# A change to a kernel

A Trainium2 kernel in Tile. Each change is traced through the code before it is run; then its result is given, and at the end why.

## The inputs

From the reference program:

~~~python
D_MODEL = 1024
BATCH = 1
SEQ = 256
DEPTH = 2
HEAD_DIM = 64
N_MOBA_HEADS = 8
N_FOX_HEADS = 8
N_ATTN_HEADS = N_MOBA_HEADS + N_FOX_HEADS
ATTN_WIDTH = N_ATTN_HEADS * HEAD_DIM
ROPE_DIMS = HEAD_DIM // 4
ROPE_THETA = 500000.0
MOBA_BLOCK = 256
MOBA_TOPK = 3
MOBA_QCHUNK = 64
FOX_QBLOCK = 128
FOX_BIAS_MEAN = 2.0
D_RNN = 1280
N_RNN_BLOCKS = 10
RNN_BLOCK_W = D_RNN // N_RNN_BLOCKS
CONV_WIDTH = 4
RG_C = 8.0
D_FF = 2816
N_EXPERTS = 8
TOP_K = 2
D_EXPERT = 3584
MOE_BLOCK = 256
N_EVEN_LAYERS = (DEPTH + 1) // 2
N_ODD_LAYERS = DEPTH // 2
NORM_EPS = 1e-6
kernel_name = "hybrid_moba_fox_rglru_moe"
~~~

The reference program's inputs, by name, type and shape:

~~~text
x: float32 [1, 256, 1024]
c: float32 [1, 1024]
w_ada: float32 [2, 1024, 6144]
b_ada: float32 [2, 6144]
norm_g: float32 [2, 4, 1024]
attn_w_in: float32 [1, 1024, 3080]
fox_b_f: float32 [1, 8]
attn_w_out: float32 [1, 1024, 1024]
ffn_w_gate: float32 [1, 1024, 2816]
ffn_w_up: float32 [1, 1024, 2816]
ffn_w_down: float32 [1, 2816, 1024]
lru_w_in: float32 [1, 1024, 2560]
lru_conv_w: float32 [1, 4, 1280]
lru_conv_b: float32 [1, 1280]
lru_w_a: float32 [1, 10, 128, 128]
lru_b_a: float32 [1, 1280]
lru_w_x: float32 [1, 10, 128, 128]
lru_b_x: float32 [1, 1280]
lru_lambda: float32 [1, 1280]
lru_w_out: float32 [1, 1280, 1024]
moe_w_router: float32 [1, 1024, 8]
moe_b_router: float32 [1, 8]
moe_w_gate: float32 [1, 8, 1024, 3584]
moe_w_up: float32 [1, 8, 1024, 3584]
moe_w_down: float32 [1, 8, 3584, 1024]
~~~

## The kernel

This version passes the check below. Parts that the changes do not touch are left out, as marked.

~~~python
from contextlib import ExitStack
import concourse.bass as bass
import concourse.tile as tile
from concourse.bass import ds
from concourse import mybir
from concourse._compat import with_exitstack
F32 = mybir.dt.float32
F32R = mybir.dt.float32r
BF16 = mybir.dt.bfloat16
U32 = mybir.dt.uint32
I32 = mybir.dt.int32
AF = mybir.ActivationFunctionType
ALU = mybir.AluOpType
AX = mybir.AxisListType
PSUM = bass.MemoryType.PSUM
P = 128
D = 1024
S = 256
KT = 8
EPS = 1e-6
NEG = -1.0e30
N_RNN = 10
N_EXP = 8
N_CH = 7
SUB = 1024
WARM = [14, 4, 2]
NRAW = 5
NHL = 8
NHL0 = 6
LENT = 30
PRE = (7, 6, 1)
LENT0 = 12
ONV = (2, 4, 6)
SM_SPEC = [
    ("ada_b", 96), ("norm_g", 64), ("conv_w", 40), ("conv_b", 10), ("rb_a", 10), ("rb_x", 10),
    ("lam", 10), ("router", 64), ("router_b", 8), ("wf", 64), ("bf", 1),
    ("ident", 128), ("mask", 256), ("utri", 128), ("iota", 128),
    ("iota8", 8), ("caps", 8), ("fold", 64),
]
SM = {}
_o = 0
for _n, _w in SM_SPEC:
    SM[_n] = (_o, _w)
    _o += _w
SM_COLS = _o
CAPS = [256, 128, 128, 64, 64, 64, 64]
def phases(chunks):
    out, prev = [], None
    for u, c in chunks:
        out += [(u, c, 0), (u, c, 1)]
        if prev:
            out.append((*prev, 2))
        prev = (u, c)
    return out + [(*prev, 2)]
def moe_phases():
    chunks = [(4 + k // N_CH, k % N_CH) for k in range(4 * N_CH)]
    out = phases([(u, c) for u in (0, 2, 3) for c in range(N_CH)] + chunks)
    for c in range(N_CH):
        k = 3 * c
        spots = [(*chunks[k], 1), (*chunks[k], 2), (*chunks[k + 1], 2)]
        for w in range(3):
            out.insert(out.index(spots[w]) + 1, (1, c, w))
    return out
MOE_PHASES = moe_phases()
def dense_plan():
    def ada(layer, s):
        return [("ada", layer, s, j) for j in range(KT)]
    def mix(main, fill):
        out, nf = [], len(fill) // 2
        nm = len(main) // 2
        done = 0
        for i in range(nm):
            out += main[2 * i:2 * i + 2]
            want = min(nf, -(-(i + 1) * nf * 6 // (nm * 5)))
            while done < want:
                out += fill[2 * done:2 * done + 2]
                done += 1
        return out + fill[2 * done:]
# ... lines 79 to 107 left out
def trunk_kernel(ctx, tc, xin, cbc, sm_d, at_d, wd, wm, out, stage=9):
    nc = tc.nc
    ctx.enter_context(tc.manual_schedule())
    V, A, T, G, SY = nc.vector, nc.scalar, nc.tensor, nc.gpsimd, nc.sync
    const = ctx.enter_context(tc.tile_pool(name="const", bufs=1))
    raws = ctx.enter_context(tc.tile_pool(name="raws", bufs=NRAW))
    hl = ctx.enter_context(tc.tile_pool(name="hl", bufs=1))
    tmp = ctx.enter_context(tc.tile_pool(name="tmp", bufs=2))
    ps = ctx.enter_context(tc.tile_pool(name="ps", bufs=1, space=PSUM))
    def bank(tag, bufs=1, dt=F32, shape=(P, 512)):
        return ps.tile(list(shape), dt, name=tag, tag=tag, bufs=bufs)
    def wbank():
        return bank("B", 4)
    x = const.tile([P, 2, D], F32, name="x")
    sm = const.tile([P, SM_COLS], F32, name="sm")
    pd = ExitStack()
    poolD = pd.enter_context(tc.tile_pool(name="poolD", bufs=1))
    cond = poolD.tile([P, D], F32, name="cond")
    modc = const.tile([P, 96], F32, name="modc")
    mhalf = const.tile([P, 2], F32, name="mhalf")
    G.memset(mhalf, -0.5)
    def C(name):
        o, w = SM[name]
        return sm[:, o:o + w]
    ident = C("ident")
    class Stream:
        def __init__(s, pages, kinds):
            s.pages, s.kinds = pages, kinds
            s.dma_at = 0
            s.at = 0
            s.raw = {}
            s.ready = []
            s.held = s.live = 0
            s.spare, s.cap, s.act = [], NHL0, True
            s.free, s.used = list(range(NHL)), []
        def load(s):
            while s.dma_at < len(s.pages):
                if s.live < NRAW:
                    make = None
                    tiles = [raws.tile([P, 2 * SUB], F32, name="raw")]
                    s.live += 1
                elif s.spare:
                    make = s.spare.pop(0)
                    tiles = make[0]()
                else:
                    return
                src = s.pages[s.dma_at]()
                src = src if len(src.shape) == 2 else src.rearrange("a p c -> p (a c)")
                w = 2 * SUB // len(tiles)
                subs = [t[:, o:o + SUB] for t in tiles for o in range(0, w, SUB)]
                s.dma_at += 1
                if s.dma_at == len(s.pages):
                    tiles, w = subs, SUB
                for i, t in enumerate(tiles):
                    SY.dma_start(t, src[:, i * w:(i + 1) * w])
                s.raw[s.dma_at - 1] = make, subs
        def step(s):
# ... lines 165 to 169 left out
            if s.at % 2 == 0:
                if make is None:
                    s.live -= 1
                elif s.at < make[1]:
                    s.spare.append(make)
                elif len(make) > 2:
                    make[3].append(make[2])
# ... lines 177 to 181 left out
            elif kind[0] != "pad":
# ... lines 183 to 185 left out
                n = 2 if s.at == len(s.kinds) else 1
                for i in range(0, SUB, SUB // n):
                    q = slice(i, i + SUB // n)
                    split(hi[:, q], lo[:, q], src[:, q], s.act)
                s.ready.append((hi, lo, kind))
        def pair(s, i, dt=F32, names=("raw", "raw")):
            return [hl.tile([P, SUB], dt, name=n, tag=f"{t}{i}") for n, t in zip(names, ("whi", "wlo"))]
        def lend_pair(s, last, then=None):
            i = s.free.pop()
            s.spare.append((lambda: s.pair(i), last, i, s.free if then is None else then))
        def release(s, n):
            s.held -= n
            s.free += s.used[:n]
            del s.used[:n]
        def fill(s, cap=None, ada=2):
            cap = s.cap if cap is None else cap
            s.load()
            while s.at < len(s.kinds):
                k = s.kinds[s.at][0]
                if k in ("ada", "pad"):
                    if ada <= 0:
                        break
                    ada -= 1
                elif len(s.ready) + s.held >= cap or not s.free:
                    break
                s.step()
            s.load()
        def next(s, want=None):
            while not s.ready:
                s.step()
            hi, lo, kind = s.ready.pop(0)
            assert want is None or kind[0] == want, (kind, want)
            s.held += 1
            return hi, lo, kind
        def done(s, n=1, ada=2):
            s.release(n)
            s.fill(ada=ada)
    plan = dense_plan()
    n_dense = wd.shape[0]
    assert n_dense == len(plan) // 2
    pages = [lambda i=i: wd[i] for i in range(n_dense)]
    kinds = list(plan)
    regs = {}
    def ranked(r, i):
        def get():
            if r not in regs:
                regs[r] = SY.value_load(regs["perm"][0:1, r:r + 1], min_val=0, max_val=N_EXP - 1)
            return wm[ds(regs[r], 1), i]
        return get
    if stage >= 4:
        for u, c, w in MOE_PHASES:
            for h in range(2):
                i = c * 6 + w * 2 + h
                pages.append((lambda i=i: wm[0:1, i]) if u == 0 else ranked(u - 1, i))
                kinds += [("gud"[w],)] * 2
    ws = Stream(pages, kinds)
    def mods(layer, which):
        o = layer * 48 + which * 8
        return modc[:, o:o + 8], C("ada_b")[:, o:o + 8]
    def norm_g(layer, i):
        o = (layer * 4 + i) * 8
        return C("norm_g")[:, o:o + 8]
    def pre_mod(layer, sc, sh, gi, ab=None, c=slice(0, 8)):
        a, b = ab or [const.tile([P, 8], F32, name=n, bufs=1) for n in ("modA", "modB")]
        m, bias = mods(layer, sc)
        V.scalar_tensor_tensor(a[:, c], m[:, c], 1.0, bias[:, c], op0=ALU.add, op1=ALU.add)
        V.tensor_tensor(a[:, c], a[:, c], norm_g(layer, gi)[:, c], op=ALU.mult)
        m, bias = mods(layer, sh)
        V.tensor_tensor(b[:, c], m[:, c], bias[:, c], op=ALU.add)
        return a, b
    rows = {}
    gcol = {}
    def gate_cols(layer, which, gi):
        g = gcol["g"] = tmp.tile([P, 8], F32, name="gcol", bufs=1)
        m, bias = mods(layer, which)
        V.tensor_tensor(g, m, bias, op=ALU.add)
        V.tensor_tensor(g, g, norm_g(layer, gi), op=ALU.mult)
    def gate_steps(pool, tag):
        g = gcol["g"]
        grow = rows["g"] = pool.tile([P, D], F32, name="grow", tag=tag, bufs=1)
        for h in range(2):
            b = wbank()
            for k in range(4):
                T.matmul(b[:, k * P:(k + 1) * P], g[:, h * 4 + k:h * 4 + k + 1].to_broadcast([P, P]),
                         ident, start=True, stop=True)
                yield
            A.activation(grow[:, h * 512:(h + 1) * 512], b, AF.Copy)
    def gate_rows():
        for _ in gate_steps(const, "grow"):
            pass
    def rstd(parts):
        v = tmp.tile([P, 1], F32, name="var", bufs=4)
        V.scalar_tensor_tensor(v, parts[:, 0:1], EPS, parts[:, 1:2], op0=ALU.add, op1=ALU.add)
        r = tmp.tile([P, 1], F32, name="rstd", bufs=4)
        G.tensor_tensor(r, v, mhalf[:, 0:1], op=ALU.pow)
        return r
    def sumsq(src_halves):
        parts = tmp.tile([P, 2], F32, name="parts", bufs=4)
        for h in range(2):
            sq = tmp.tile([P, 512], BF16, name="sq", bufs=1)
            A.activation(sq, src_halves[h], AF.Square, scale=1.0 / 32, accum_out=parts[:, h:h + 1])
        return parts
    def new_xs():
        return const.tile([P, 2, D], F32, name="xs", tag="xs", bufs=1)
    def pre_norm(tt, xs):
        r = rstd(sumsq([x[:, tt, :512], x[:, tt, 512:]]))
        for h in range(2):
            c = slice(h * 512, (h + 1) * 512)
            V.tensor_scalar(xs[:, tt, c], x[:, tt, c], r, None, op0=ALU.mult)
        return r
    def post_norm(tt, y):
        r = rstd(sumsq(y))
        yg = tmp.tile([P, D], F32, name="yg", bufs=1)
        for h in range(2):
            V.tensor_tensor(yg[:, h * 512:(h + 1) * 512], y[h], rows["g"][:, h * 512:(h + 1) * 512],
                            op=ALU.mult)
        for h in range(2):
            c = slice(h * 512, (h + 1) * 512)
            V.scalar_tensor_tensor(x[:, tt, c], yg[:, c], r, x[:, tt, c], op0=ALU.mult, op1=ALU.add)
    def transposes(xs, tt, banks):
        for k in range(KT):
            T.transpose(banks[k // 2][:, (k % 2) * 256 + tt * P:(k % 2) * 256 + (tt + 1) * P],
                        xs[:, tt, k * P:(k + 1) * P], ident)
    def split(hi, lo, v32, act=False):
        if act:
            A.activation(hi, v32, AF.Copy)
        else:
            V.tensor_copy(hi, v32)
        V.tensor_tensor(lo, v32, hi.bitcast(F32), op=ALU.subtract)
    def new_hT():
        return [const.tile([P, KT, S], F32R, name=n, tag=n, bufs=1) for n in ("hThi", "hTlo")]
    def make_hT(banks, a, b, pool, hT, ks=range(KT), act=False):
        for k in ks:
            v32 = pool.tile([P, S], F32, name="v32", bufs=2)
            A.activation(v32, banks[k // 2][:, (k % 2) * 256:(k % 2) * 256 + 256], AF.Identity,
                         scale=a[:, k:k + 1], bias=b[:, k:k + 1])
            split(hT[0][:, k], hT[1][:, k], v32, act)
        return hT
    def mm3(o, lh, ll, rh, rl, start, stop):
        T.matmul(o, lh, rh, start=start, stop=False)
        T.matmul(o, lh, rl, start=False, stop=False)
        T.matmul(o, ll, rh, start=False, stop=stop)
    def wstat(o, w, hi, lo):
        wh, wl, _ = w
        for k in range(KT):
            c = slice(k * P, (k + 1) * P)
            mm3(o, wh[:, c], wl[:, c], hi[:, k], lo[:, k], k == 0, k == KT - 1)
    def y_banks():
        return [[bank("y0"), bank("y1")], [bank("t", 2), bank("t", 2)]]
    def down(Y, tt, yh, yl, w, start, stop):
        for h in range(2):
            c = slice(h * 512, (h + 1) * 512)
            mm3(Y[tt][h], yh, yl, w[0][:, c], w[1][:, c], start, stop)
    def warm(b, w, n):
        for _ in range(n):
            T.matmul(b, w[:, :P], w[:, :512], start=True, stop=True)
    def finish(Y, last, nxt):
# ... lines 343 to 347 left out
        for tt in range(2):
            post_norm(tt, Y[tt])
        if not nxt:
            return None, None
        rs = []
# ... lines 353 to 358 left out
    def store():
        SY.dma_start(out.rearrange("(t p) d -> p t d", p=P), x)
    pa = ExitStack()
    poolA = pa.enter_context(tc.tile_pool(name="poolA", bufs=1))
    qk, qk32 = {}, {}
    for j in range(2, 8):
        for kind in "qk":
            qk[kind, j] = [poolA.tile([P, S], F32R, name=f"{kind}{n}{j}") for n in ("hi", "lo")]
    vhi = poolA.tile([P, 2, D], F32R, name="vhi")
    vlo = poolA.tile([P, 2, D], F32R, name="vlo")
    id8 = poolA.tile([8, 8], F32R, name="id8")
    c8h = poolA.tile([8, S], F32R, name="c8h")
    c8l = poolA.tile([8, S], F32R, name="c8l")
    pb = ExitStack()
    poolH = pb.enter_context(tc.tile_pool(name="poolH", bufs=1))
    at = poolH.tile([P, 640], F32, name="at")
# ... lines 375 to 415 left out
    wf_hi = poolH.tile([P, 64], F32R, name="wf_hi")
    wf_lo = poolH.tile([P, 64], F32R, name="wf_lo")
    split(wf_hi, wf_lo, C("wf"))
    V.tensor_copy(id8, ident[:8, :8])
    def rope(kind, j):
        q32 = qk32.pop((kind, j))
        rb = wbank()
        T.matmul(rb[:, :S], rot, q32, start=True, stop=True)
        t2 = poolH.tile([P, S], F32, name="rt2", bufs=2)
        V.tensor_tensor(t2, rb[:, :S], sinT, op=ALU.mult)
        G.tensor_tensor(q32, q32, cosT, op=ALU.mult)
        V.tensor_tensor(q32, t2, q32, op=ALU.add)
        split(*qk[kind, j], q32, True)
    s8 = const.tile([P, N_RNN], F32, name="s8")
    s4 = const.tile([P, N_RNN], F32, name="s4")
    def forget():
# ... lines 432 to 435 left out
        z, za, ones8 = [poolH.tile([8, S], F32, name=n) for n in ("fz", "fza", "ones8")]
        e1, e2, e3, msk = [poolH.tile([P, N_RNN], F32, name=n) for n in ("e1", "e2", "e3", "msk")]
# ... lines 438 to 469 left out
    qk01 = const.tile([P, 8, S], F32R, name="qk01", tag="xs", bufs=1)
    for n in range(4):
        qk["qk"[n % 2], n // 2] = qk01[:, 2 * n], qk01[:, 2 * n + 1]
    QA = [0, 0, 1, 1, 1, 0, 1, 1, 1, 2, 2, 1, 1, 1, 1, 1]
    QB = [2, 0, 1, 1, 2, 2, 3, 1, 3, 1]
    QC = [0, 2, 1, 1, 1, 2, 0, 2, 0, 1]
    pend, fox = None, forget()
    for i in range(16):
# ... lines 478 to 481 left out
        if j < 4:
            qk32[kind, j] = poolH.tile([P, S], F32, name="qk32", tag="v32", bufs=2)
# ... lines 484 to 494 left out
    poolB = pb.enter_context(tc.tile_pool(name="poolB", bufs=1))
    mask = C("mask")
    pts = []
    pt4 = const.tile([P, 4, 512], F32R, name="pt4", tag="hThi", bufs=1)
    pr4 = const.tile([P, 4, 384], F32, name="pr4", tag="hTlo", bufs=1)
    for i in range(2):
        ph, pl = pt4[:, 2 * i], pt4[:, 2 * i + 1]
        V.memset(ph[:, 384:512].bitcast(F32), 0.0)
        V.memset(pl[:, 384:512].bitcast(F32), 0.0)
        pts.append((ph, pl))
    def scores(p):
        (qh, ql), (kh, kl) = qk["q", p], qk["k", p]
        mx = poolB.tile([P, 4], F32, name="mx", bufs=2)
        res = []
        for hh in range(2):
# ... lines 510 to 528 left out
    def exps(res, mx):
        sums = poolB.tile([P, 4], F32, name="sums", bufs=2)
        for hh in range(2):
            for tt in range(2):
                c = slice(0, P) if tt == 0 else slice(P, 384)
                j = hh * 2 + tt
                A.activation(res[hh][:, c], res[hh][:, c], AF.Exp, scale=0.125, bias=mx[:, j:j + 1],
                             accum_out=sums[:, j:j + 1])
        return sums
    def norms(res, sums):
        for hh in range(2):
            for tt in range(2):
                c = slice(0, P) if tt == 0 else slice(P, 384)
                r = sums[:, hh * 2 + tt:hh * 2 + tt + 1]
                A.activation(res[hh][:, c], res[hh][:, c], AF.Copy, scale=r)
    def turn(p, res):
        for hh in range(2):
            pr = res[hh]
            b = wbank()
            T.transpose(b[:, 0:P], pr[:, P:2 * P], ident)
            T.transpose(b[:, P:2 * P], pr[:, 0:P], ident)
            T.transpose(b[:, 2 * P:3 * P], pr[:, 2 * P:3 * P], ident)
            ph, pl = pts[hh]
            A.activation(ph[:, :384], b[:, :384], AF.Copy)
            V.tensor_tensor(pl[:, :384], b[:, :384], ph[:, :384].bitcast(F32), op=ALU.subtract)
    def heads_out(p):
        b = wbank()
        c = slice(p * P, p * P + P)
        for hh in range(2):
            ph, pl = pts[hh]
            for kt in range(2):
                t = slice(kt * 256, kt * 256 + 256)
                mm3(b[:, hh * 256:hh * 256 + 256], vhi[:, kt, c], vlo[:, kt, c], ph[:, t], pl[:, t],
                    kt == 0, kt == 1)
        oh = poolB.tile([P, S], F32R, name="oh", bufs=2)
        ol = poolB.tile([P, S], F32R, name="ol", bufs=2)
        for hh in range(2):
# ... lines 566 to 568 left out
        for hh in range(2):
# ... lines 570 to 573 left out
    Y = y_banks()
    def o_of(t):
        return lambda tt: t[:, (1 - tt) * P:(2 - tt) * P]
    probs, outs = {}, {}
    for p in range(10):
# ... lines 579 to 614 left out
    poolH = pa.enter_context(tc.tile_pool(name="poolF", bufs=1))
# ... lines 616 to 618 left out
    Y = y_banks()
    for c in range(6):
# ... lines 621 to 627 left out
        for j in range(n):
            w = ws.next("fu")
            wstat(bs[j][:, S:], w, hi, lo)
            sg = poolH.tile([P, S], F32, name="sg", bufs=2)
            A.activation(sg, bs[j][:, :S], AF.Silu)
            a32 = poolH.tile([P, S], F32, name="a32", bufs=2)
            V.tensor_tensor(a32, sg, bs[j][:, S:], op=ALU.mult)
            ah = poolH.tile([P, S], F32R, name="ah", bufs=5)
            al = poolH.tile([P, S], F32R, name="al", bufs=5)
# ... lines 637 to 639 left out
        def part(t):
            return lambda tt: t[:, tt * P:(tt + 1) * P]
        if c == 2:
            gate_cols(0, 5, 3)
# ... lines 644 to 661 left out
    pa.close()
    def lend(make, last):
        ws.spare.append((make, len(plan) + 2 * last))
    def spare(tag, w=2 * SUB, pool=None, bufs=1):
        return (pool or poolM).tile([P, w], F32, name="raw", tag=tag, bufs=bufs)
    pa = ExitStack()
    poolR = pa.enter_context(tc.tile_pool(name="poolR", bufs=1))
    conv = poolR.tile([P, N_RNN, S], F32, name="conv")
    rg, aa = [[poolR.tile([P, 5, S], F32, name=f"{t}{g}", tag=f"{t}{g}") for g in range(2)]
# ... lines 671 to 673 left out
    ge = poolR.tile([P, N_RNN, S], F32, name="ge")
    cw, cb_ = C("conv_w"), C("conv_b")
    axw = []
    def conv_step(n, b):
        u = b[:, :S]
        cv = conv[:, n]
        A.activation(cv, u, AF.Identity, scale=cw[:, 30 + n:31 + n], bias=cb_[:, n:n + 1])
        for j in (2, 1, 0):
            sft = 3 - j
            V.scalar_tensor_tensor(cv[:, sft:], u[:, :S - sft], cw[:, j * 10 + n:j * 10 + n + 1], cv[:, sft:],
                                   op0=ALU.mult, op1=ALU.add)
    chl = {}
    def conv_split(n):
        ch = poolR.tile([P, S], F32R, name="ch", bufs=2)
        cl = poolR.tile([P, S], F32R, name="cl", bufs=2)
        split(ch, cl, conv[:, n], True)
        chl[n] = ch, cl
    def gates_mm(n):
        w = axw[n // 4]
        b = wbank()
        ch, cl = chl.pop(n)
        for g in range(2):
            c = slice((n % 4) * 256 + g * P, (n % 4) * 256 + g * P + P)
            mm3(b[:, g * S:(g + 1) * S], w[0][:, c], w[1][:, c], ch, cl, True, True)
        return b
    def gates_act(n, b):
        A.activation(rg[n // 5][:, n % 5], b[:, :S], AF.Sigmoid, bias=C("rb_a")[:, n:n + 1])
        ig = poolR.tile([P, S], F32, name="ig", bufs=2)
        A.activation(ig, b[:, S:], AF.Sigmoid, bias=C("rb_x")[:, n:n + 1])
        V.tensor_tensor(conv[:, n], conv[:, n], ig, op=ALU.mult)
        if n in (3, 7, 9):
            ws.done()
    ys = {}
    def recur(g):
        r, a_, c = rg[g], aa[g], conv[:, 5 * g:5 * g + 5]
        A.activation(r, r, AF.Sqrt)
        V.scalar_tensor_tensor(r, a_, 1.0, r, op0=ALU.add, op1=ALU.mult)
        V.tensor_tensor(r, r, c, op=ALU.mult)
        V.memset(a_[:, :, 0:1], 0.0)
        V.tensor_tensor_scan(*[t.rearrange("p n s -> p (n s)") for t in (c, a_, r)], 0.0,
                             op0=ALU.mult, op1=ALU.add)
    def gated(a, z):
        g = a // 5
        if a % 5 == 0:
            ys[g] = [poolR.tile([P, 5, S], F32R, name="y", tag=f"{t}{g}") for t in ("rg", "aa")]
        V.tensor_tensor(conv[:, a:z], conv[:, a:z], ge[:, a:z], op=ALU.mult)
        split(*[t[:, a - 5 * g:z - 5 * g] for t in ys[g]], conv[:, a:z], True)
    def exp_tanh(f, dst, scale, g):
        for i in range(5):
            n = 5 * g + i
            A.activation(dst[g][:, i], rg[g][:, i], f, scale=scale[:, n:n + 1])
    def gelu(n):
        A.activation(ge[:, n:n + 2], gbk.pop(n).rearrange("p (a b) -> p a b", a=2), AF.Gelu_apprx_tanh)
    beside = {
        2: [lambda: exp_tanh(AF.Exp, aa, s8, 0)],
        3: [lambda: exp_tanh(AF.Exp, aa, s8, 1), lambda: gate_cols(1, 2, 1)],
        4: [lambda: exp_tanh(AF.Tanh, rg, s4, 0)],
        5: [lambda: exp_tanh(AF.Tanh, rg, s4, 1), lambda: recur(0)],
        6: [lambda: gelu(0), lambda: gelu(2), lambda: gated(0, 4)],
        7: [lambda: recur(1), lambda: gelu(4), lambda: gated(4, 5)],
        8: [lambda: gelu(6), lambda: gated(5, 8)],
        9: [lambda: gelu(8)],
    }
    gbk = {}
    for n in range(2 * N_RNN):
# ... lines 739 to 754 left out
            conv_split(n - 1)
        if n < N_RNN:
            conv_step(n, b)
        if 2 <= n < N_RNN + 2:
            gates_act(n - 2, gb)
        if n < N_RNN:
            ws.done()
        else:
            for f in beside.get(m, []):
                f()
            ws.act = m not in ONV
            ws.done(ada=4)
    ws.act = True
    if stage > 3:
        lend(lambda: [spare("hThi", pool=const)], 90)
        lend(lambda: [spare("hTlo", pool=const)], 90)
        for _ in range(2):
            ws.lend_pair(len(plan) + 2 * LENT)
    gated(8, 10)
    Y = y_banks()
    last = []
    for n in range(N_RNN):
        ws.cap = 5
        w = ws.next("lo")
        yh, yl = [t[:, n % 5] for t in ys[n // 5]]
        def part(t):
            return lambda tt: t[:, tt * P:(tt + 1) * P]
        if n < 8:
            for tt in range(2):
                down(Y, tt, part(yh)(tt), part(yl)(tt), w, n == 0, False)
# ... lines 785 to 792 left out
    def router(tt, banks):
        t = slice(tt * P, (tt + 1) * P)
        if not tt:
            rsb["h"] = poolR.tile([P, KT, S], F32, name="h32", tag="ge")
# ... lines 797 to 807 left out
    if stage > 3:
        for tt in range(2):
            router(tt, banks)
    if stage == 3:
        store()
        pa.close()
        pd.close()
        return
    pa.close()
    pd.close()
    pa = ExitStack()
    poolM = pa.enter_context(tc.tile_pool(name="poolM", bufs=1))
    xsp = [poolM.tile([P, 2, D], F32R, name=n, tag=n) for n in ("xhi", "xlo")]
    lend(lambda: [spare(t, SUB, bufs=2) for t in ("xTh", "xTl")], 12)
    lend(lambda: [spare("grow", SUB, const), spare("half", SUB)], 100)
    lend(lambda: [spare("xs", 2 * SUB, const)], 20)
    place = []
    ws.lend_pair(len(plan) + 2 * LENT0, place)
    ws.load()
    p1 = poolM.tile([P, 2, 8], F32, name="p1")
    wt = poolM.tile([P, 2, 8], F32, name="wt")
    iota, iota8 = C("iota"), C("iota8")
    lT = poolM.tile([8, S], F32, name="lT", tag="PT", bufs=4)
    A.activation(lT, lb[:8, 256:], AF.Copy)
    for tt in range(2):
        T.matmul(lb[:, tt * 8:tt * 8 + 8], lT[:, tt * P:(tt + 1) * P], ident[:8, :8], start=True, stop=True)
    def tokens_lo(tt):
        V.scalar_tensor_tensor(xsp[1][:, tt], x[:, tt], rx[tt], xsp[0][:, tt].bitcast(F32),
                               op0=ALU.mult, op1=ALU.subtract)
    for tt in range(2):
        A.activation(xsp[0][:, tt], x[:, tt], AF.Copy, scale=rx[tt])
    lg = poolM.tile([P, 2, 8], F32, name="lg")
    m8 = poolM.tile([P, 2, 8], F32, name="m8")
    ix = poolM.tile([P, 2, 8], U32, name="ix")
    ixf = poolM.tile([P, 2, 8], F32, name="ixf")
    g2 = poolM.tile([P, 2, 2], F32, name="g2")
    oh0 = poolM.tile([P, 2, 8], F32, name="oh0")
    sel = poolM.tile([P, 2, 8], BF16, name="sel")
    utri = poolM.tile([P, P], BF16, name="utri")
    one = poolM.tile([P, 1], BF16, name="one")
# ... lines 848 to 872 left out
    def column(t, e):
        return lambda tt: t[:, tt, e:e + 1]
    def gather(items, cols, units, new_bank=lambda: bank("t", 2), taken={}):
        pp = poolM.tile([P, 2, 256], F32R, name="pp", tag="pp", bufs=1)
        o = 0
        offs = []
        for col, n, base in items:
            offs.append(o)
            V.scalar_tensor_tensor(pp[:, :, o:o + n], iota[:, :n].unsqueeze(1).to_broadcast([P, 2, n]),
                                   float(base), col(slice(0, 2)).to_broadcast([P, 2, n]), op0=ALU.add,
                                   op1=ALU.is_equal)
            o += n
        assert o == 256
        res = []
        for i in cols:
            if items[i][1] == 64:
                if len(res) % 2 == 0:
                    xc2 = const.tile([P, 2, KT, P], F32R, name="xTc", tag="hTlo" if res else "hThi", bufs=1)
                xc = xc2[:, len(res) % 2]
                res.append((xc[:, :, 0:64], xc[:, :, 64:128], xc))
            else:
                if i in taken:
                    xh, xl = [t.rearrange("p (k s) -> p k s", k=KT) for t in taken[i]]
                else:
                    xh = poolM.tile([P, KT, P], F32R, name="xTh", bufs=2)
                    xl = poolM.tile([P, KT, P], F32R, name="xTl", bufs=2)
                res.append((xh, xl, None))
        for i in range(3):
            yield
        for k in range(KT):
            if k % 2 == 0:
                b = new_bank()
            c = slice(k * P, (k + 1) * P)
            ob = b[:, (k % 2) * 256:(k % 2) * 256 + 256]
            for tt in range(2):
                T.matmul(ob, xsp[0][:, tt, c], pp[:, tt], start=tt == 0, stop=False)
                T.matmul(ob, xsp[1][:, tt, c], pp[:, tt], start=False, stop=tt == 1)
            if k % 2 == 0:
                continue
            first = offs[cols[0]]
            n = offs[cols[-1]] + items[cols[-1]][1] - first
            v = poolM.tile([P, 2 * S], F32, name="vg", tag="v32", bufs=1)
            v = v.rearrange("p (a q s) -> p a q s", q=2, s=n)[:, (k // 2) % (256 // n)]
            for q in range(2):
                j = k - 1 + q
                A.activation(v[:, q], b[:, q * 256 + first:q * 256 + first + n], AF.Identity,
                             scale=ma[:, j:j + 1], bias=mb[:, j:j + 1])
            kk = slice(k - 1, k + 1)
            for r, i in zip(res, cols):
                o = offs[i] - first
                split(r[0][:, kk], r[1][:, kk], v[:, :, o:o + items[i][1]], True)
            yield
            yield
        for r, u in zip(res, units):
            u.x.append(r)
    def mm2(o, both, rh, rl, start, stop):
        if not stop:
            T.matmul(o, both, rh, start=start, stop=False)
        T.matmul(o[:64], both[:, :64], rl, start=False, stop=False)
        if stop:
            T.matmul(o, both, rh, start=False, stop=True)
    hc2 = []
    def packed_hT():
        if not hc2:
            t = const.tile([P, 2, 4, P], F32R, name="hTc", tag="grow", bufs=1)
            hc2.extend([t[:, 0], t[:, 1]])
        hc2.append(hc2.pop(0))
        return hc2[0]
    class Unit:
        def __init__(s, rank, weight, kind, base=0):
            s.rank, s.weight, s.kind, s.base = rank, weight, kind, base
            s.wide, s.packed = kind == "A", kind == "C"
            s.tiles = 2 if s.wide else 1
            s.pt, s.x, s.sums = [], [], None
        def maps(s):
            for i in range(s.tiles):
                m = poolM.tile([P, 2, S], F32, name="map", tag="v32", bufs=1)[:, :, :P]
                for tt in range(2):
                    o, src = m[:, tt], iota
                    if s.packed:
                        o = o.rearrange("p (a b) -> p a b", a=2)
                        src = iota[:, :64].unsqueeze(1).to_broadcast([P, 2, 64])
                    if s.sums:
                        V.tensor_scalar(o, src, s.rank(tt), s.weight(tt), op0=ALU.is_equal, op1=ALU.mult)
                    else:
                        V.tensor_scalar(o, src, float(s.base + i * P), s.rank(tt), op0=ALU.add,
                                        op1=ALU.is_equal)
                for _ in range(4):
                    yield
                b = bank("t", 2)
                for tt in range(2):
                    T.transpose(b[:, tt * P:(tt + 1) * P], m[:, tt], ident)
                pt = poolM.tile([P, S], F32, name="PT", bufs=4)
                A.activation(pt, b[:, :S], AF.Copy)
                s.pt.append(pt)
                yield
# ... lines 969 to 983 left out
        def act_gate(s, gb):
            res = []
            for t in range(s.tiles):
                g = poolM.tile([P, 512], F32, name="sg", bufs=2)
                A.activation(g, gb[t], AF.Copy if s.packed else AF.Silu)
                res.append(g)
            return res
        def act_up(s, g, ub):
            if s.packed:
                u = poolM.tile([P, 512], F32, name="sg", bufs=2)
                A.activation(u, ub[0], AF.Copy)
                return [g[0], u]
            for t in range(s.tiles):
                V.tensor_tensor(g[t], g[t], ub[t], op=ALU.mult)
            return g
        def turn(s, a):
            if s.packed:
# ... lines 1001 to 1004 left out
                                 C("fold"), start=True, stop=True)
                v = poolM.tile([P, 2, S], F32, name="v32", bufs=1)[:, 0]
                A.activation(v, b[:, :256], AF.Silu)
                V.tensor_tensor(v, v, b[:, 256:], op=ALU.mult)
                yield None
                hc = packed_hT()
                v3 = v.rearrange("p (j s) -> p j s", j=4)
                split(hc[:, :, :64], hc[:, :, 64:], v3, True)
                yield [hc]
            res = []
            for t in range(s.tiles):
                b = bank("t", 2)
                for j in range(4):
                    T.transpose(b[:, j * P:(j + 1) * P], a[t][:, j * P:(j + 1) * P], ident)
                hh = poolM.tile([P, 512], F32R, name="hTh", bufs=2)
                hlo = poolM.tile([P, 512], F32R, name="hTl", bufs=2)
                A.activation(hh, b, AF.Copy)
                V.tensor_tensor(hlo, b, hh.bitcast(F32), op=ALU.subtract)
                res.append((hh, hlo))
            yield res
        def down(s, ws_, hT, c, beside, end):
            def piece(yb, w, t, j, first, last):
                for h in range(2):
                    q = slice(h * 512, h * 512 + 512)
                    if s.packed:
                        mm2(yb[h], hT[0][:, j], w[0][:, q], w[1][:, q], first, last)
                    else:
                        hh, hlo = hT[t]
                        sl = slice(j * P, (j + 1) * P)
                        mm3(yb[h], hh[:, sl], hlo[:, sl], w[0][:, q], w[1][:, q], first, last)
            if not s.wide:
                if c == 0:
                    s.yb = [bank("y0"), bank("y1")]
                for j in range(4):
                    w = ws_.next("d")
                    piece(s.yb, w, 0, j, c == 0 and j == 0, c == N_CH - 1 and j == 3)
                    if j == 3:
                        end()
# ... lines 1043 to 1045 left out
            if c == 0:
                s.ya = poolM.tile([P, 2, D], F32, name="ya", tag="xhi")
# ... lines 1048 to 1067 left out
    class Moe:
        def __init__(s, stream, first):
            s.ws, s.first, s.late, s.tasks = stream, first, [], []
            s.gate, s.turns, s.hT = {}, [], {}
        def tick(s):
            for q in (s.late, s.tasks):
                while q:
                    try:
                        next(q[0])
                        return
                    except StopIteration:
                        q.pop(0)
        def drain(s, q):
            while q:
                for _ in q.pop(0):
                    pass
        def phase(s, u, c, w, ph_last=False):
            def beside(i):
                if i == 0 and w == 1:
                    s.gate[u] = u.act_gate(s.gate[u])
                for t in s.turns[:]:
                    if t[2] or i == 3 or (ph_last and i):
                        s.turn(t)
                s.tick()
                if i == 3 and w == 1:
                    s.turns.append([u, c, False, u.turn(u.act_up(s.gate.pop(u), ub))])
            if w == 2 and (u, c) not in s.hT:
                s.finish_turn(u, c)
            if w == 0:
# ... lines 1097 to 1105 left out
        def turn(s, t):
            t[2] = True
            h = next(t[3])
            if h:
                s.hT[t[0], t[1]] = h
                s.turns.remove(t)
        def finish_turn(s, u, c):
            for t in s.turns[:]:
                while t in s.turns and t[:2] == [u, c]:
                    s.turn(t)
        def down(s, u, c, hT, beside):
            if c == 0 and not u.wide:
                s.drain(s.late)
            def end():
                if c == N_CH - 1:
                    if len(u.pt) < u.tiles:
                        s.drain(s.tasks)
                    s.drain(s.late)
                    s.late.append(s.scatter(u))
                    s.tick()
            u.down(s.ws, hT, c, beside, end)
        def scatter(s, u):
            if u.wide:
                y = [u.ya[:, t] for t in range(2)]
            else:
                y = tmp.tile([P, D], F32, name="ysb", tag="yg", bufs=1)
# ... lines 1132 to 1136 left out
            if s.first:
                total["acc"] = const.tile([P, 2, D], F32, name="acc", tag="xs", bufs=1)
            acc = total["acc"]
            for tt in range(2):
                for h in range(2):
                    q = slice(h * 512, h * 512 + 512)
                    b = u.sums[tt][h] if u.sums else bank("t", 2)
                    for t in range(u.tiles):
                        T.matmul(b, u.pt[t][:, tt * P:(tt + 1) * P], y[t][:, q], start=t == 0 and not u.sums,
                                 stop=t == u.tiles - 1)
                    if u.sums:
# ... lines 1148 to 1155 left out
        def finish(s, close):
            s.drain(s.tasks)
            for ready in s.late.pop(0):
                if ready:
                    next(close)
            s.drain([close])
    unit0 = Unit(column(p1, 0), column(wt, 0), "B")
    prep = gather([(column(p1, 0), P, 0), (column(p1, 1), P, 0)], [0], [unit0], wbank)
    next(prep)
    tokens_lo(1)
# ... lines 1166 to 1168 left out
    cnts = poolM.tile([P, 8], F32, name="cnts")
    srt = poolM.tile([P, 8], F32, name="srt")
    perm = poolM.tile([P, 8], U32, name="perm")
    permf = poolM.tile([P, 8], F32, name="permf")
    permi = poolM.tile([P, 8], I32, name="permi")
    V.tensor_copy(cnts, rb[:, 16:24])
    over = poolM.tile([P, 1], F32, name="over")
    overi = poolM.tile([P, 1], I32, name="overi")
    ohr = poolM.tile([P, 7, 8], F32, name="ohr")
    pr = poolM.tile([P, 2, 7], F32, name="pr")
    wtr = poolM.tile([P, 2, 7], F32, name="wtr")
    jk = poolM.tile([P, 8], F32, name="jk")
    def ranks():
        V.tensor_tensor(g2[:, :, 1:2], m8[:, :, 1:2], m8[:, :, 0:1], op=ALU.subtract)
        A.activation(g2[:, :, 1:2], g2[:, :, 1:2], AF.Exp)
        V.tensor_scalar(g2[:, :, 0:1], g2[:, :, 1:2], 1.0, None, op0=ALU.add)
        V.reciprocal(g2[:, :, 0:1], g2[:, :, 0:1])
        V.tensor_tensor(g2[:, :, 1:2], g2[:, :, 1:2], g2[:, :, 0:1], op=ALU.mult)
        for tt in range(2):
            V.tensor_scalar(wt[:, tt], wt[:, tt], g2[:, tt, 1:2], None, op0=ALU.mult)
            V.scalar_tensor_tensor(wt[:, tt], oh0[:, tt], g2[:, tt, 0:1], wt[:, tt], op0=ALU.mult, op1=ALU.add)
        yield
        V.tensor_copy(srt[:, 7:8], cnts[:, 0:1])
        V.memset(cnts[:, 0:1], -1.0)
        V.max(ixf[:, 0], cnts)
        V.max_index(perm, ixf[:, 0], cnts)
        V.tensor_copy(srt[:, 0:7], ixf[:, 0, 0:7])
        yield
        V.tensor_copy(permf, perm)
        V.tensor_copy(permi, permf)
        regs["perm"] = permi
        yield
        V.tensor_tensor(srt, srt, C("caps"), op=ALU.subtract)
        V.tensor_reduce(over, srt, axis=AX.X, op=ALU.max)
        V.tensor_scalar(over, over, 0.0, None, op0=ALU.max)
        V.tensor_copy(overi, over)
        yield
        V.tensor_tensor(ohr, iota8.unsqueeze(1).to_broadcast([P, 7, 8]),
                        permf[:, 0:7].unsqueeze(2).to_broadcast([P, 7, 8]), op=ALU.is_equal)
        prod = poolM.tile([P, 512], F32, name="sg", bufs=2)[:, :112]
        prod = prod.rearrange("p (t r e) -> p t r e", t=2, r=7)
        for src, dst in ((p1, pr), (wt, wtr)):
            V.tensor_tensor(prod, src.unsqueeze(2).to_broadcast([P, 2, 7, 8]),
                            ohr.unsqueeze(1).to_broadcast([P, 2, 7, 8]), op=ALU.mult)
            V.tensor_reduce(dst, prod, axis=AX.X, op=ALU.add)
            yield
    total = {}
    moe = Moe(ws, True)
    units = [unit0] + [Unit(column(pr, r), column(wtr, r), "ABBCCCC"[r]) for r in range(7)]
    def quad():
        return [(column(pr, r), 64, 0) for r in range(3, 7)]
    def lend_lo():
        lend(lambda: [spare("xlo")], len(pages))
        yield
    def gather_pair():
        yield from gather(pair, [0, 1], units[2:4], taken={1: ws.pair(place[0], F32R, ("xTh", "xTl"))})
    pair = [(column(pr, r), P, 0) for r in (1, 2)]
    both = [(column(pr, 0), P, b) for b in (0, P)]
    plan = {
        (0, 0, 0): [ranks(), unit0.maps()],
        (0, 4, 0): [gather_pair()],
        (2, 2, 0): [units[2].maps()],
        (3, 2, 0): [units[3].maps()],
        (3, 4, 0): [gather(quad(), [0, 1, 2, 3], units[4:8])],
        (3, 5, 2): [gather(both, [0, 1], [units[1]] * 2), lend_lo()],
        (1, 1, 0): [units[1].maps()],
    }
    for r in range(4, 8):
        plan[r, 2, 0] = [units[r].maps()]
    def preload():
        for tt in range(2):
            for h, q in enumerate(cols):
                if tt and h:
                    yield
                b = units[7].sums[tt][h] = wbank()
                T.matmul(b, ident, total["acc"][:, tt, q], start=True, stop=False)
                yield
    cols = [slice(0, 512), slice(512, 1024)]
    units[7].sums = [[None] * 2 for _ in range(2)]
    plan[PRE] = [preload()]
    for ph in MOE_PHASES:
        if ph == (7, 3, 0):
            gate_cols(1, 5, 3)
            moe.tasks.append(gate_steps(const, "hThi"))
            flag = nc.values_load(overi[0:1, 0:1], min_val=0, max_val=S)
        if ph == (4, 0, 0):
            ws.free.append(place.pop())
        moe.tasks += plan.get(ph, [])
        ws.cap = 3 if ph in MOE_PHASES[-4:] else 4 if ph in MOE_PHASES[-7:] else NHL
        moe.phase(units[ph[0]], *ph[1:], ph == MOE_PHASES[-2])
    res = const.tile([P, 2, D], F32, name="res", tag="hTlo")
    def closing(y):
        rs = []
        for tt in range(2):
            parts = sumsq(y[tt])
            for h, q in enumerate(cols):
                V.tensor_tensor(res[:, tt, q], y[tt][h], rows["g"][:, q], op=ALU.mult)
            rs.append(rstd(parts))
            yield
        for tt in range(2):
            for q in cols:
                V.scalar_tensor_tensor(res[:, tt, q], res[:, tt, q], rs[tt], x[:, tt, q], op0=ALU.mult, op1=ALU.add)
                SY.dma_start(out[tt * P:(tt + 1) * P, q], res[:, tt, q])
    acc = total["acc"]
    moe.finish(closing(units[7].sums))
    for tt in range(2):
        for h, q in enumerate(cols):
            A.activation(acc[:, tt, q], units[7].sums[tt][h], AF.Copy)
    with tc.If(flag > 0):
        capv = poolM.tile([P, 8], F32, name="capv")
        ctr = poolM.tile([P, 1], F32, name="ctr")
        tt8 = poolM.tile([P, 8], F32, name="tt8")
        V.tensor_scalar(capv, iota8, 0.0, float(P), op0=ALU.is_equal, op1=ALU.mult)
# ... lines 1282 to 1287 left out
        ro = poolM.tile([P, 2, 2], F32, name="ro")
        zero = poolM.tile([P, 2, 1], F32, name="zero")
        V.memset(zero, 0.0)
        xsp[:] = [poolM.tile([P, 2, D], F32R, name=n, tag=n) for n in ("xhi", "xlo")]
        for tt in range(2):
            r = rstd(sumsq([x[:, tt, :512], x[:, tt, 512:]]))
            for h in range(2):
                q = slice(h * 512, (h + 1) * 512)
                z = poolM.tile([P, 512], F32, name="sg", bufs=2)
                V.tensor_scalar(z, x[:, tt, q], r, None, op0=ALU.mult)
                split(xsp[0][:, tt, q], xsp[1][:, tt, q], z, True)
        with tc.For_i(0, N_EXP) as e:
# ... lines 1300 to 1305 left out
            un = Unit(column(ro, 0), column(ro, 1), "B")
            for _ in gather([(un.rank, P, 0), (column(zero, 0), P, 0)], [0], [un]):
                pass
            for _ in un.maps():
                pass
            pg, kd = [], []
            order = phases([(0, c) for c in range(N_CH)])
            for u, c, w in order:
                for h in range(2):
                    pg.append(lambda c=c, w=w, h=h: wm[ds(e, 1), c * 6 + w * 2 + h])
                    kd += [("gud"[w],)] * 2
            m = Moe(Stream(pg, kd), False)
            for ph in order:
                m.phase(un, *ph[1:])
            m.drain(m.late)
        moe.drain([closing([[acc[:, tt, q] for q in cols] for tt in range(2)])])
    pa.close()
def dense_pieces(i):
# ... lines 1324 to 1330 left out
    ax[:10, 1] = i["lru_w_x"][0]
    ax = ax.reshape(3, 8, P, P).transpose(0, 2, 1, 3).reshape(3, P, SUB)
    def ks(w, j):
        return w[:, j * P:(j + 1) * P].reshape(KT, P, P).transpose(1, 0, 2).reshape(P, SUB)
    def rows(w, j):
        return w[j * P:(j + 1) * P]
    def piece(kind):
# ... lines 1338 to 1342 left out
        if k == "v":
            _, h, q = kind
            w = win[q * 256:(q + 1) * 256, 2048 + h * 512:2048 + (h + 1) * 512]
            return w.reshape(2, P, 512).transpose(1, 0, 2).reshape(P, SUB)
        if k == "q":
            return ks(win, kind[1])
# ... lines 1349 to 1364 left out
        if k == "ax":
            return ax[kind[1]]
        return np.zeros((P, SUB), lin.dtype)
    plan = dense_plan()
    out = np.empty((len(plan) // 2, P, 2, SUB), lin.dtype)
    for n, kind in enumerate(plan):
        out[n // 2, :, n % 2] = piece(kind)
    return out.reshape(len(plan) // 2, P, 2 * SUB)
def layout(i):
    import numpy as np
    f = np.float32
    def cols(a):
        a = np.asarray(a)
        return a.reshape(-1, P).T
    sm = np.zeros((P, SM_COLS), f)
    def put(name, v):
        o, w = SM[name]
        sm[:v.shape[0], o:o + w] = v
# ... lines 1383 to 1402 left out
    at = np.zeros((P, 640), f)
    half = 8
    inv = np.power(f(500000.0), -np.arange(half, dtype=f) / f(half)).astype(f)
    ang = (np.arange(S, dtype=f)[:, None] * inv[None, :]).astype(f)
    cos, sin = np.cos(ang.astype(np.float64)).astype(f), np.sin(ang.astype(np.float64)).astype(f)
    at[:, 0:256] = 1.0
    for hh in range(2):
        for d in range(half):
            for o, sg in ((0, -1.0), (half, 1.0)):
                r = hh * 64 + o + d
                at[r, 0:256] = cos[:, d]
                at[r, 256:512] = sin[:, d]
                src = hh * 64 + (half - o) + d
                at[src, 512 + r] = sg
    mg = i["moe_w_gate"][0].reshape(8, 4, 2, P, N_CH, 512)
    mu = i["moe_w_up"][0].reshape(8, 4, 2, P, N_CH, 512)
    md = i["moe_w_down"][0].reshape(8, N_CH, 2, 2, P, D)
    wm = np.empty((8, N_CH, 3, 2, P, 2, SUB), f)
    for n, w in enumerate((mg, mu)):
        t = w.transpose(0, 4, 1, 3, 2, 5).reshape(8, N_CH, 2, 2, P, SUB)
        wm[:, :, n] = t.transpose(0, 1, 2, 4, 3, 5)
    wm[:, :, 2] = md.transpose(0, 1, 2, 4, 3, 5)
    wm = wm.reshape(8, N_CH * 6, P, 2 * SUB)
    return {
        "x": np.ascontiguousarray(i["x"][0]),
# ... lines 1428 to 1430 left out
_INS = ["x", "c", "sm", "at", "wd", "wm"]
def kernel(**inputs):
# ... lines 1433 to 1438 left out
    for name in _INS:
        a = laid[name]
        arrays[f"in_{name}_dram"] = a
        args.append(nc.dram_tensor(f"in_{name}_dram", a.shape, mybir.dt.from_np(a.dtype),
                                   kind="ExternalInput").ap())
    args.append(nc.dram_tensor("out_0_dram", (S, D), F32, kind="ExternalOutput").ap())
# ... lines 1445 to 1449 left out
~~~

## The check

Each version is built for the chip and then run in the instruction-level simulator with its race detector on. The run must end, and the outputs must be finite and agree with the reference within bounds. A version can fail by a data race, a semaphore race, a deadlock, NaN or inf, wrong values, a read of memory that it has not written, or a refusal by the build. The simulator fills memory that was never written with NaN and refuses most reads of bytes that still belong to an earlier tile. Tile gives a tile its slot at its first write; tiles of one tag take their slots in the order in which the code first writes them, while other ready work may be reordered; a deadlock over slots is found when the kernel is built.

## Change 1, to the kernel above

~~~diff
--- before.py
+++ after.py
@@ -28,6 +28,8 @@
 NHL = 8
 NHL0 = 6
 LENT = 30
+KL = 18
+GL = 30
 PRE = (7, 6, 1)
 LENT0 = 12
 ONV = (2, 4, 6)
@@ -44,6 +46,7 @@
     _o += _w
 SM_COLS = _o
 CAPS = [256, 128, 128, 64, 64, 64, 64]
+STEP = 3
 def phases(chunks):
     out, prev = [], None
     for u, c in chunks:
@@ -53,10 +56,10 @@
         prev = (u, c)
     return out + [(*prev, 2)]
 def moe_phases():
-    chunks = [(4 + k // N_CH, k % N_CH) for k in range(4 * N_CH)]
-    out = phases([(u, c) for u in (0, 2, 3) for c in range(N_CH)] + chunks)
+    chunks = [(5 + k // N_CH, k % N_CH) for k in range(3 * N_CH)]
+    out = phases([(u, c) for u in (0, 4, 2, 3) for c in range(N_CH)] + chunks)
     for c in range(N_CH):
-        k = 3 * c
+        k = int(STEP * c)
         spots = [(*chunks[k], 1), (*chunks[k], 2), (*chunks[k + 1], 2)]
         for w in range(3):
             out.insert(out.index(spots[w]) + 1, (1, c, w))
@@ -766,8 +769,8 @@
             ws.done(ada=4)
     ws.act = True
     if stage > 3:
-        lend(lambda: [spare("hThi", pool=const)], 90)
-        lend(lambda: [spare("hTlo", pool=const)], 90)
+        lend(lambda: [spare("hThi", pool=const)], KL)
+        lend(lambda: [spare("hTlo", pool=const)], KL)
         for _ in range(2):
             ws.lend_pair(len(plan) + 2 * LENT)
     gated(8, 10)
@@ -819,7 +822,7 @@
     poolM = pa.enter_context(tc.tile_pool(name="poolM", bufs=1))
     xsp = [poolM.tile([P, 2, D], F32R, name=n, tag=n) for n in ("xhi", "xlo")]
     lend(lambda: [spare(t, SUB, bufs=2) for t in ("xTh", "xTl")], 12)
-    lend(lambda: [spare("grow", SUB, const), spare("half", SUB)], 100)
+    lend(lambda: [spare("grow", SUB, const), spare("half", SUB)], GL)
     lend(lambda: [spare("xs", 2 * SUB, const)], 20)
     place = []
     ws.lend_pair(len(plan) + 2 * LENT0, place)
@@ -1226,10 +1229,10 @@
     both = [(column(pr, 0), P, b) for b in (0, P)]
     plan = {
         (0, 0, 0): [ranks(), unit0.maps()],
-        (0, 4, 0): [gather_pair()],
+        (0, 4, 0): [gather(quad(), [0, 1, 2, 3], units[4:8])],
+        (4, 3, 0): [gather_pair()],
         (2, 2, 0): [units[2].maps()],
         (3, 2, 0): [units[3].maps()],
-        (3, 4, 0): [gather(quad(), [0, 1, 2, 3], units[4:8])],
         (3, 5, 2): [gather(both, [0, 1], [units[1]] * 2), lend_lo()],
         (1, 1, 0): [units[1].maps()],
     }
@@ -1251,7 +1254,7 @@
             gate_cols(1, 5, 3)
             moe.tasks.append(gate_steps(const, "hThi"))
             flag = nc.values_load(overi[0:1, 0:1], min_val=0, max_val=S)
-        if ph == (4, 0, 0):
+        if ph == (5, 0, 0):
             ws.free.append(place.pop())
         moe.tasks += plan.get(ph, [])
         ws.cap = 3 if ph in MOE_PHASES[-4:] else 4 if ph in MOE_PHASES[-7:] else NHL
~~~

### Trace

1. The hunks in order.
   - New constants `KL = 18`, `GL = 30`, `STEP = 3`.
   - `moe_phases`: `chunks` shrinks from 28 entries (units 4 to 7) to 21 (units 5 to 7). Unit 4 now runs right after unit 0. Unit 1 is still interleaved at `k = int(STEP * c)`.
   - The `hThi`/`hTlo` page lends end at 18 instead of 90. The `grow`+`half` lend ends at 30 instead of 100.
   - `gather(quad())` moves from (3,4,0) to (0,4,0), and `gather_pair()` from (0,4,0) to (4,3,0).
   - `ws.free.append(place.pop())` moves from (4,0,0) to (5,0,0).

2. Phase list by hand. `phases` gives (0,0,0),(0,0,1),(0,1,0),(0,1,1),(0,0,2),(0,2,0),(0,2,1),(0,1,2),(0,3,0),(0,3,1),(0,2,2),(0,4,0), and so on. (0,4,0) has index 11, so pages 22 and 23 of the expert stream. (4,0,0) has index 20 and (4,0,1) index 21.
   The tail is (7,4,0),(7,4,1),(7,3,2),(7,5,0),(7,5,1),(7,4,2),(7,6,0),(7,6,1),(7,5,2),(7,6,2).

3. Are the indices of `spots` in bounds? At c=0, k=0: (5,0,1),(5,0,2),(5,1,2). At c=3, k=9: chunks[9]=(6,2) and chunks[10]=(6,3). At c=6, k=18: chunks[18]=(7,4) and chunks[19]=(7,5). The length is 21, so indexing closes. Unit 1's last three phases fall after (7,4,1), (7,4,2) and (7,5,2). Before the change k=18 meant (6,4), and unit 1 was over after (6,5,2).

4. Resulting tail: ...,(7,4,1),(1,6,0),(7,3,2),(7,5,0),(7,5,1),(7,4,2),(1,6,1),(7,6,0),(7,6,1),(7,5,2),(1,6,2),(7,6,2). `PRE = (7, 6, 1)` is unchanged, so `preload()` is queued two phases before (1,6,2). In the old list only (7,5,2) and (7,6,2) followed `PRE`.

5. Does `preload` run before (1,6,2)? `tick` takes `late` first, then `tasks`, one step per `beside(i)`. Unit 6's scatter entered `late` at (6,6,2), just after (7,0,1). `units[7].maps()` came at (7,2,0), and `gate_steps` with 8 yields at (7,3,0). More than ten phases follow, so both queues are empty by (7,6,1).
   `preload` writes sums[0][0], then sums[0][1], then sums[1][0] on successive ticks, takes one bare `yield`, and then writes sums[1][1]. That is five ticks: those of (7,6,1) and the first of (7,5,2). It is finished before (1,6,2).

6. What does `preload` hold? Each `b = units[7].sums[tt][h] = wbank()` is a tile of tag `B`, which has 4 bufs. All four slots are then live until `closing(units[7].sums)` and the later `A.activation(acc[:, tt, q], units[7].sums[tt][h], AF.Copy)`, both written after the last phase. No further `B` tile can get a slot after `PRE`. (7,5,2) and (7,6,2) write only y0/y1 and `t`, which suits that.

7. What does (1,6,2) need? `piece(yb, ...)` loops `for h in range(2)` over `yb[h]`, so the wide path needs at least two accumulating PSUM banks per tile. The wide part after `s.ya = ...` is left out in the middle, so the tag must be inferred from the bank budget. PSUM has 8 banks: y0, y1, two `t`, four `B`.
   - y0 and y1 hold `s.yb` of unit 7 from c==0 with `stop` only at `c == N_CH - 1 and j == 3`. They are still open in (1,6,2).
   - `t` serves `turn`, `maps` and `scatter`, which `beside` runs in the middle of a `down`. Holding both `t` banks across `beside` would itself block those.
   - That leaves `B`, idle in the old schedule whenever (1,c,2) ran.

8. Consequence if the banks are `B`. The fifth `B` tile's first write is a unit 1 matmul on the TensorE queue. It waits for the release of sums[0][0]. That release waits for the reads in `closing`, which need the unit 7 scatter matmuls into the same sums. Those matmuls come later in the same TensorE queue, and `tc.manual_schedule()` keeps each engine's instructions in the written order. The cycle cannot resolve, and a slot deadlock is found at build.

9. Consequence if the banks are not `B`. Does the result still hold? `scatter` for unit 1 is appended to `s.late` only by `end()` at c==6, in (1,6,2). Unit 1 has `sums` None, so it takes `bank("t", 2)` and adds to `total["acc"]`. `preload`'s `T.matmul(b, ident, total["acc"][:, tt, q], ...)` has read `acc` already.
   `closing` reads `units[7].sums`, and afterwards `acc` is overwritten from those sums. Unit 1, the second-ranked expert with up to 256 tokens, would be missing from the output. So the alternative is wrong values. Either way this placement fails.

10. The `hThi`/`hTlo` lends. `make` is put back while `s.at < make[1]`, that is up to sub 36, page 18. A slot freed at page 17 is reloaded with a page about ten further on, near 28. The quad gather first writes `xTc` at its fourth tick, the end of (0,4,0), when about 48 subs are consumed and at most 8 more are ready, so near page 28. The margin is thin. `step` is partly left out, so this stays open, and its failure would also be a slot cycle.

11. The `grow` lend. `packed_hT` first writes `hTc` in the turn of unit 4 chunk 0, no earlier than (4,0,1), page 42 or later. With the end at page 30 and about ten pages in flight, this closes.

12. `place`. `ws.lend_pair(len(plan) + 2 * LENT0, place)` retires near page 12. `gather_pair` reads `place[0]` at (4,3,0), later than before. Unit 3's gate and up phases last read that pair in (3,6,1), which precedes (5,0,0), where the slot returns to `ws.free`. Closed.

13. `pr` for the quad gather comes from `ranks()`, about six steps queued at (0,0,0). Eleven phases of four ticks precede (0,4,0). Closed.

14. `PT` has 4 bufs. From unit 5 on, the order is 5, 1a, 1b, 6, 7. Unit 7's tile reuses unit 5's slot, whose scatter is past. Closed.

15. Ranking. The unit 1 tail after `PRE` is certain from the printed schedule. The bank budget points to a `B` slot cycle, which would appear while the kernel is built, ahead of any numeric comparison. If the hidden wide path avoids `B`, the lost expert gives wrong values. The forecast is a deadlock, with wrong values as the runner-up.

Verdict before the run: it deadlocks (chance of passing: 4 in 100).

### Result

The version deadlocked.

~~~text
DeadlockException: Deadlock detected!
Tile xTc_5959 (needed by I-6007, InstActivation from kernel.py::314) is waiting for a slot of tag 'hThi' of pool 'const' (bufs=1); all of that tag's slots are held by raw_5711.
Tile raw_6113 (needed by I-6115, InstDMACopy from kernel.py::165) is waiting for a slot of tag 'whi0' of pool 'hl' (bufs=1); all of that tag's slots are held by raw_5756.
If the tiles on a line above must be live at the same time, raise bufs= for their tag or give some of them another tag.
  line 1448, in kernel: with tile.TileContext(nc) as tc:
~~~

## Trying a fix

Step 10 left this fault open, and `xTc_5959` waiting for `hThi` behind `raw_5711` is its slot cycle; the `whi0` line (`raw_6113`, `raw_5756`) follows from the stalled splits. `KL` is at fault; 12, the end of the lends needed at (0,4,0) before, closes it. Steps 4 to 9 give a hidden fault: unit 1 ends after `PRE`.

~~~diff
--- before.py
+++ after.py
@@ -29,5 +29,5 @@
 NHL0 = 6
 LENT = 30
-KL = 18
+KL = 12
 GL = 30
 PRE = (7, 6, 1)
@@ -62,4 +62,6 @@
         k = int(STEP * c)
         spots = [(*chunks[k], 1), (*chunks[k], 2), (*chunks[k + 1], 2)]
+        if c == N_CH - 1:
+            spots = [(1, c - 1, 2), (*chunks[k - 1], 2), (1, c, 1)]
         for w in range(3):
             out.insert(out.index(spots[w]) + 1, (1, c, w))
~~~

Thirteen page buffers at most are in flight, so a page retired at index 10 is reloaded with page 23, consumed within (0,4,0). The last unit 1 phases become (1,6,0) after (1,5,2), and (1,6,1), (1,6,2) after (7,3,2). Four phases then stand before `PRE`, enough for the scatter into `acc` before `preload`. The risk lies in the left-out wide path, where adjacent unit 1 phases need banks and pairs, and in the page order. Chance of passing: 77 in 100.

The patched version passed the check.

The run confirms the two hunks together, in the simulator and not on a chip; neither was tested alone, so unit 1's tail and the value 12 as a needed bound stay unproven. The patch cures the fault for the check. It gives up reloading `hThi` and `hTlo` when one of pages 11 to 16 retires, and the even spacing of unit 1's last phases. A later phase for `gather(quad())` would be another place to mend.

## Why change 1 failed

The rule comes from the code and the message: under `tc.manual_schedule()` a lent slot's last page must be split before the borrower's first write, because a `split` written after that write waits behind it on the engine they share (here ScalarE, whose copy begins the `split`), and the slot is free only after that `split` has read the page. `KL = 18` let a page near 27 into the slot. With three of eight pairs lent, at most about page 25 was split. Before the change, (3,4,0) at page 106 stood against an end of 90.

On a chip. The build stops while the instructions are being ordered, so no program exists and nothing reaches a chip.

The trace in hindsight. The forecast was right, but by a wrong cause. Steps 6 to 8 and 15 built a tag `B` cycle; step 15's "points to a `B` slot cycle" is false as the first stop, since the message names `hThi`. Step 10 stood at the real place and left it open. Its "at most 8 more ready, so near page 28" is false: three pairs are lent, so `s.free` allows five, held ones included, near page 25. Its "A slot freed at page 17" is one page late: `s.at < make[1]` is strict, so in step 2's page numbers the last page that can give the slot back is 16.

Steps 7 and 8 rested on the left-out wide `down`. The tail of unit 1 after `PRE` was never run with the slot fault gone: the patched version ends unit 1 four phases before `PRE`. So the result settles step 10's doubt and nothing about `B`. Step 9's "second-ranked expert" is also false, though nothing rests on it: unit 1 takes `column(pr, 0)`, the first of the seven ranks.

To carry over. When a lent one-buffer slot's end or its borrower's first write moves, compare the last page reloaded into it (here at most the end minus two, plus the number of page buffers then in flight) with the pages already split at that write, counting only the hi/lo pairs not lent out.
